# A change to a kernel

A Trainium2 kernel in Tile. Each change is traced through the code before it is run; then its result is given, and at the end why.

## The inputs

From the reference program:

~~~python
D_MODEL = 1024
BATCH = 1
SEQ = 256
DEPTH = 2
DEC_BATCH = 1
DEC_SEQ = 1024
PAST_LEN = 256
GRID_W = 64
POOL_WINDOWS = (2, 4, 8, 16)
N_POOL_GROUPS = len(POOL_WINDOWS)
POOL_WIDTH = D_MODEL // 4
POOL_GROUP = POOL_WIDTH // N_POOL_GROUPS
ATTN_WIDTH = D_MODEL // 2
N_HEADS = 4
V_DIM = ATTN_WIDTH // N_HEADS
QK_DIM = V_DIM // 2
Q_BLOCK = 128
ROPE_BASE = 10000.0
ROPE_AXIS_DIM = QK_DIM // 2
CHUNK = 128
SGU_WIDTH = D_MODEL // 4
SGU_GROUPS = 4
SGU_GROUP_DIM = SGU_WIDTH // SGU_GROUPS
QK_WIDTH = N_HEADS * 2 * QK_DIM
IN_WIDTH = POOL_WIDTH + 2 * QK_WIDTH + ATTN_WIDTH + 2 * SGU_WIDTH
MIX_WIDTH = POOL_WIDTH + ATTN_WIDTH + SGU_WIDTH
SPLITS = (POOL_WIDTH, POOL_WIDTH + QK_WIDTH, POOL_WIDTH + 2 * QK_WIDTH,
          POOL_WIDTH + 2 * QK_WIDTH + ATTN_WIDTH)
D_FF = -(-8 * D_MODEL // (3 * 256)) * 256
N_MOD = 6
EPS = 1e-6
kernel_name = "hybrid_pool_diffattn_sgu_prefix_dit_step"
~~~

The reference program's inputs, by name, type and shape:

~~~text
x_prompt: float32 [1, 256, 1024]
x_sample: float32 [1, 1024, 1024]
cache_k: float32 [1, 2, 256, 4, 128]
cache_v: float32 [1, 2, 256, 4, 128]
c: float32 [1, 1024]
c_ctx: float32 [1024]
norm1_g: float32 [2, 1024]
w_ada: float32 [2, 1024, 6144]
b_ada: float32 [2, 6144]
w_in: float32 [2, 1024, 2304]
w_pool: float32 [2, 4, 64, 64]
pool_scale: float32 [2, 256]
lam_q1: float32 [2, 64]
lam_k1: float32 [2, 64]
lam_q2: float32 [2, 64]
lam_k2: float32 [2, 64]
subln_g: float32 [2, 128]
sgu_norm_g: float32 [2, 256]
w_sgu: float32 [2, 4, 128, 128]
b_sgu: float32 [2, 4, 128]
w_out: float32 [2, 1024, 1024]
norm2_g: float32 [2, 1024]
w_ffn_in: float32 [2, 1024, 5632]
w_ffn_out: float32 [2, 2816, 1024]
final_g: float32 [1024]
~~~

## The kernel

This version passes the check below.

~~~python
import math
from contextlib import ExitStack
import numpy as np
import concourse.bass as bass
import concourse.bacc as bacc
import concourse.tile as tile
from concourse import mybir
from concourse.bass_utils import run_bass_kernel_spmd
F32 = mybir.dt.float32
F32R = mybir.dt.float32r
AF = mybir.ActivationFunctionType
ALU = mybir.AluOpType
AX = mybir.AxisListType
PSUM = bass.MemoryType.PSUM
DRAM = bass.MemoryType.DRAM
P = 128
D = 1024
KD = D // P
DEPTH = 2
SEQ = 256
DEC = 1024
T = SEQ + DEC
PAST = 256
NH = 4
DFF = 2816
NF = DFF // P
NKEY = PAST + DEC
GRID_W = 64
EPS = 1e-6
CH = ((0, 256), (256, 512), (768, 512))
COND = (0, 1, 1)
WINDOWS = (2, 4, 8, 16)
PADW = 8 + SEQ + 8 + DEC + 8
PADO = (8, 8 + SEQ + 8, 8 + SEQ + 8 + 512)
SWAP = [(i + 16) % 32 for i in range(32)]
C_N1, C_N2, C_NF = 0, 16, 32
C_ADA, C_PS, C_SUB, C_BS = 40, 136, 140, 142
C_IW, C_RT = 150, 152
NCOL = 152 + 2 * 16
def build(tc, d):
    nc = tc.nc
    V, S, G, PE = nc.vector, nc.scalar, nc.gpsimd, nc.tensor
    top = ExitStack()
    cp = top.enter_context(tc.tile_pool(name="cp", bufs=1))
    sm = top.enter_context(tc.tile_pool(name="sm", bufs=2))
    wp = top.enter_context(tc.tile_pool(name="wp", bufs=1))
    actp = top.enter_context(tc.tile_pool(name="actp", bufs=1))
    psb = top.enter_context(tc.tile_pool(name="psb", bufs=2, space=PSUM))
    dr = top.enter_context(tc.tile_pool(name="dr", bufs=1, space=DRAM))
    top.enter_context(tc.manual_schedule(engines={mybir.EngineType.PE}))
    uid = [0]
    def nm(s):
        uid[0] += 1
        return f"{s}_{uid[0]}"
    def opened(stack, name, **kw):
        return stack.enter_context(tc.tile_pool(name=nm(name), bufs=1, reuse_waits="tile", **kw))
    def psum(tag="b", pool=None):
        return (pool or psb).tile([P, 512], F32, tag=tag, name=nm("ps"))
    condr = cp.tile([P, KD, 2], F32, name="condr")
    nc.sync.dma_start(condr, d["condT"])
    cols = cp.tile([P, NCOL], F32, name="cols")
    nc.scalar.dma_start(cols, d["cols"])
    ident = cp.tile([P, P], F32, name="ident")
    nc.scalar.dma_start(ident, d["ident"])
    misc = cp.tile([P, 10], F32, name="misc")
    V.memset(misc[:, 0:2], 1.0 / D)
    V.memset(misc[:, 2:4], 1.0 / P)
    V.memset(misc[:, 4:5], EPS)
    V.memset(misc[:, 5:6], 0.0)
    ones_d, ones_e, epst, zerot = misc[:, 0:2], misc[:, 2:4], misc[:, 4:5], misc[:, 5:6]
    nlam = [misc[:, 6 + l:7 + l] for l in range(DEPTH)]
    subg = [misc[:, 8 + l:9 + l] for l in range(DEPTH)]
    mods = [cp.tile([P, 48, 2], F32, name=f"mod{l}") for l in range(DEPTH)]
    A1 = [cp.tile([P, KD, 2], F32, name=f"A1_{l}") for l in range(DEPTH)]
    A2 = [cp.tile([P, KD, 2], F32, name=f"A2_{l}") for l in range(DEPTH)]
    KS = [dr.tile([2, NH, P, SEQ + NKEY], F32R, name=f"KS{l}") for l in range(DEPTH)]
    QS = [dr.tile([2, NH, P, T], F32R, name=f"QS{l}") for l in range(DEPTH)]
    VS = [dr.tile([T, NH * P], F32, name=f"VS{l}") for l in range(DEPTH)]
    MS = [dr.tile([2, 4, P, T], F32R, name=f"MS{l}") for l in range(DEPTH)]
    XS = dr.tile([D, T], F32, name="XS")
    def ld(dst, src):
        nc.sync.dma_start(dst.bitcast(F32), src.bitcast(F32))
    def raw_slab(src):
        raw = wp.tile([P, 1024], F32, tag="raw", bufs=2, name=nm("raw"))
        nc.sync.dma_start(raw, src)
        return raw
    def split(hi, lo, src):
        S.copy(hi, src)
        V.tensor_sub(lo, src, hi.bitcast(F32))
    queue, ready = [], []
    def want(l):
        queue.extend(d["w_vuv"][l, 1, j] for j in range(4))
        queue.extend(d["w_in"][l, j] for j in range(2))
        queue.extend(d["w_vuv"][l, 0, j] for j in range(4))
        queue.extend(d["w_in"][l, 6 + h] for h in range(NH))
        queue.extend(d["w_in"][l, 2 + h] for h in range(NH))
        queue.extend(d["w_out"][l, m] for m in range(8))
        for f in range(NF + 1):
            if f < NF:
                queue.extend(d["w_fi"][l, f, i] for i in range(2))
            if f >= 2 and f % 2 == 0:
                queue.extend(d["w_fo"][l, (f - 2 + i) * P:(f - 1 + i) * P] for i in range(2))
    def fetch(n):
        while queue and len(ready) < n:
            raw = raw_slab(queue.pop(0))
            w = wp.tile([P, 2, 1024], F32R, tag="w", bufs=4, name=nm("w"))
            split(w[:, 0], w[:, 1], raw)
            ready.append(w)
    def load_w(n):
        fetch(4)
        return [ready.pop(0) for _ in range(n)]
    for l in range(DEPTH):
        want(l)
    def mm3(ps, ops):
        n = 3 * len(ops)
        i = 0
        for wh, wl, xh, xl in ops:
            for a, b in ((wl, xh), (wh, xl), (wh, xh)):
                PE.matmul(ps, lhsT=a, rhs=b, start=(i == 0), stop=(i == n - 1))
                i += 1
    def wslice(w, k):
        return w[:, 0, k * P:(k + 1) * P], w[:, 1, k * P:(k + 1) * P]
    def proj(ps, w, h):
        mm3(ps, [wslice(w, k) + (h[:, 0, k], h[:, 1, k]) for k in range(KD)])
    def act_tiles(nme, last=3):
        return [actp.tile([P, 2, KD, n], F32R, tag=f"act{c}", name=nm(nme))
                for c, (t0, n) in enumerate(CH[:last])]
    def rsqrt(r, t, v, eps, eps_col):
        S.activation(r, v, AF.Sqrt, bias=eps_col)
        V.reciprocal(r, r)
        V.scalar_tensor_tensor(t, in0=v, scalar=eps, in1=r, op0=ALU.add, op1=ALU.mult)
        V.scalar_tensor_tensor(t, in0=t, scalar=-0.5, in1=r, op0=ALU.mult, op1=ALU.mult)
        V.scalar_tensor_tensor(r, in0=t, scalar=1.5, in1=r, op0=ALU.add, op1=ALU.mult)
    def ada_first(pool):
        scond = pool.tile([P, KD, 32], F32, name="scond")
        V.memset(scond, 0.0)
        S.activation(scond[:, :, 0:2], condr, AF.Silu)
        ps = psum()
        for k in range(KD):
            for u in range(2):
                wt = pool.tile([P, 1024], F32, tag="adaw", bufs=5, name=nm("adaw"))
                nc.sync.dma_start(wt, d["w_ada0"][k * P:(k + 1) * P, u * 1024:(u + 1) * 1024])
                for i in range(2):
                    j = 2 * u + i
                    PE.matmul(ps[32 * j:32 * j + 32, :], lhsT=scond[:, k], rhs=wt[:, i * 512:(i + 1) * 512],
                              start=(k == 0), stop=(k == KD - 1), tile_position=(0, 32 * j))
        row = pool.tile([P, 512], F32, tag="nt", bufs=ntb[0], name=nm("adar"))
        S.copy(row, ps)
        pt = psb.tile([P, 4, 4, 32], F32, tag="b", name=nm("adat"))
        for t in range(4):
            PE.transpose(pt[:, t].rearrange("p a b -> p (a b)"), row[:, t * P:(t + 1) * P], ident)
        for q in range(2):
            V.tensor_add(mods[0][:, 0:16, q].rearrange("p (j t) -> p j t", t=4),
                         pt[:, :, :, q].rearrange("p t j -> p j t"),
                         cols[:, C_ADA:C_ADA + 16].rearrange("p (j t) -> p j t", t=4))
    def ada_cond(pool):
        condb = pool.tile([P, 2, D], F32, name=nm("condb"))
        nc.gpsimd.dma_start(condb, d["cond"].partition_broadcast(P))
        S.activation(condb, condb, AF.Silu)
        return condb
    def ada_row(l, j, condb):
        wt = raw_slab(d["w_adaT"][l, j])
        junk = psum()
        for q in range(2):
            acc = cols[:, C_ADA + l * 48 + j:C_ADA + l * 48 + j + 1]
            for u in range(2):
                o = mods[l][:, j, q:q + 1]
                V.tensor_tensor_reduce(
                    out=junk, in0=wt[:, u * 512:(u + 1) * 512], in1=condb[:, q, u * 512:(u + 1) * 512],
                    scale=1.0, scalar=acc, op0=ALU.mult, op1=ALU.add, accum_out=o)
                acc = o
    def gain(dst, l, col, g0):
        for q in range(2):
            V.scalar_tensor_tensor(
                dst[:, :, q], in0=mods[l][:, g0:g0 + KD, q], scalar=1.0,
                in1=cols[:, col:col + KD], op0=ALU.add, op1=ALU.mult)
    ntb = [2]
    class Norm:
        def __init__(self, tmp, acc, x, c):
            self.x, self.c, self.n = x, c, CH[c][1]
            self.acc, self.used = acc, set()
            self.tmp = lambda: tmp()[:, :self.n]
        def sq(self, k, eng):
            i = 0 if eng is G else 1
            if i not in self.used:
                self.used.add(i)
                S.activation(self.acc[i], self.x[:, k], AF.Square)
                return
            t = self.tmp()
            S.activation(t, self.x[:, k], AF.Square)
            eng.tensor_add(self.acc[i], self.acc[i], t)
        def sqs(self):
            for k in range(KD):
                self.sq(k, G if k in (0, 2, 5) else V)
        def stat(self):
            nt = self.n // P
            if len(self.used) == 2:
                V.tensor_add(self.acc[0], self.acc[0], self.acc[1])
            ps = psum()
            for i in range(nt):
                PE.transpose(ps[:, i * P:(i + 1) * P], self.acc[0][:, i * P:(i + 1) * P], ident)
            w = sm.tile([P, 3, 4], F32, tag="nst", name=nm("nst"))
            v, t = w[:, 0, :nt], w[:, 1, :nt]
            self.rs = w[:, 2, :nt]
            V.reduce_sum(t, ps[:, :self.n].rearrange("p (a b) -> p a b", b=P), axis=AX.X)
            V.tensor_scalar(v, t, 1.0 / D, EPS, op0=ALU.mult, op1=ALU.add)
            rsqrt(self.rs, t, v, 0.0, zerot)
        def rows(self):
            self.rb = psum()[:, :self.n]
            for i in range(self.n // P):
                PE.transpose(self.rb[:, i * P:(i + 1) * P], self.rs[:, i:i + 1].to_broadcast([P, P]), ident)
        def mod(self, h, l, Ag, sh0, ks=range(KD)):
            if ks[0] == 0:
                self.rows()
            q = COND[self.c]
            for k in ks:
                t = self.tmp()
                V.scalar_tensor_tensor(t, in0=self.x[:, k], scalar=Ag[l][:, k, q:q + 1], in1=self.rb,
                                       op0=ALU.mult, op1=ALU.mult)
                sh = mods[l][:, sh0 + k, q:q + 1]
                S.activation(h[:, 0, k], t, AF.Identity, bias=sh)
                V.scalar_tensor_tensor(h[:, 1, k], in0=t, scalar=sh, in1=h[:, 0, k].bitcast(F32),
                                       op0=ALU.add, op1=ALU.subtract)
    def norms(pool, xs, bufs=3):
        acc = pool.tile([P, 2, T], F32, tag="ft", bufs=bufs, name=nm("nacc"))
        def tmp():
            return pool.tile([P, 512], F32, tag="nt", bufs=ntb[0], name=nm("nt"))
        return [Norm(tmp, [acc[:, i, t0:t0 + n] for i in range(2)], xs[c], c) for c, (t0, n) in enumerate(CH)]
    def lam_setup(pool, l):
        lamv = pool.tile([P, 320], F32, tag="wsr", name=nm("lamv"))
        nc.gpsimd.dma_start(lamv[:, :256], d["lamv"][l].partition_broadcast(P))
        e = sm.tile([P, 2], F32, tag="le", name=nm("le"))
        for i in range(2):
            b = 2 * i * 64
            V.tensor_tensor_reduce(out=lamv[:, 256:], in0=lamv[:, b:b + 64], in1=lamv[:, b + 64:b + 128],
                                   scale=1.0, scalar=0.0, op0=ALU.mult, op1=ALU.add,
                                   accum_out=e[:, i:i + 1])
        S.activation(e, e, AF.Exp)
        li = 0.8 - 0.6 * math.exp(-0.3 * l)
        t = sm.tile([P, 1], F32, tag="lt", name=nm("lt"))
        V.tensor_sub(t, e[:, 0:1], e[:, 1:2])
        V.tensor_scalar(nlam[l], t, li, -1.0, op0=ALU.add, op1=ALU.mult)
        V.tensor_scalar_mul(subg[l], cols[:, C_SUB + l:C_SUB + l + 1], 1.0 - li)
    def scores(ps, kb, aq, m, q0, nkey, mid=None):
        for o in range(0, nkey, 512):
            if o == 1024 and mid:
                mid()
            n = min(512, nkey - o)
            for p in range(2):
                PE.matmul(ps[:, o:o + n], lhsT=aq[:, m, q0:q0 + P], rhs=kb[m][1 - p][:, o:o + n],
                          start=(p == 0), stop=(p == 1))
    def row_max(ps, st, m, nkey):
        V.reduce_max(st[:, m:m + 1], ps[:, :nkey], axis=AX.X, negate=True)
    def row_exp(E, ps, st, m, nkey):
        S.activation(E, ps[:, :nkey], AF.Exp, bias=st[:, m:m + 1], accum_out=st[:, 2 + m:3 + m])
    def combine(l, E, st):
        c = sm.tile([P, 2], F32, tag="ac", name=nm("ac"))
        V.reciprocal(c[:, 0:1], st[:, 3:4])
        V.scalar_tensor_tensor(c[:, 1:2], in0=st[:, 2:3], scalar=nlam[l], in1=c[:, 0:1],
                               op0=ALU.mult, op1=ALU.mult)
        V.scalar_tensor_tensor(E[0], in0=E[1], scalar=c[:, 1:2], in1=E[0], op0=ALU.mult, op1=ALU.add)
    def weigh(o, pt, vt, b, nb, nk):
        for i in range(nb):
            PE.matmul(o[:, :P], lhsT=pt[:, i * P:(i + 1) * P], rhs=vt(b + i),
                      start=(b + i == 0), stop=(b + i == nk - 1))
    def keep(pool, o, ps, ss):
        S.copy(o, ps[:, :P])
        j = pool.tile([P, P], F32, tag="oj", bufs=1, name=nm("oj"))
        S.activation(j, o, AF.Square, accum_out=ss)
    def out_scale(r, t, ss, s1):
        V.tensor_mul(t, s1, s1)
        V.tensor_scalar_mul(ss, ss, 1.0 / P)
        V.scalar_tensor_tensor(ss, in0=t, scalar=EPS, in1=ss, op0=ALU.mult, op1=ALU.add)
        rsqrt(r, t, ss, 0.0, zerot)
    def out_norm(l, o, r, hi, lo):
        ps = psum()
        for i in range(4):
            V.tensor_scalar_mul(o[:, i], o[:, i], r[:, i:i + 1])
            PE.transpose(ps[:, i * P:(i + 1) * P], o[:, i], ident)
        S.mul(hi, ps, subg[l])
        V.scalar_tensor_tensor(lo, in0=ps, scalar=subg[l], in1=hi.bitcast(F32), op0=ALU.mult, op1=ALU.subtract)
    def load_x(pools, src):
        out = []
        for c, (t0, n) in enumerate(CH):
            x = pools[c].tile([P, KD, n], F32, name=nm("x"))
            out.append((x, lambda x=x, t0=t0, n=n: nc.sync.dma_start(
                x, src[:, t0:t0 + n].rearrange("(k p) t -> p k t", p=P))))
        return [o[0] for o in out], [o[1] for o in out]
    xp = ExitStack()
    xpool = opened(xp, "xp")
    xs, go = load_x([xpool] * 3, d["xT"])
    go[1]()
    ns = norms(xpool, xs, 1)
    ns[1].sqs()
    hs = act_tiles("h1")
    ada_first(xpool)
    gain(A1[0], 0, C_N1, KD)
    ns[1].stat()
    ns[1].mod(hs[1], 0, A1, 0)
    uvw = load_w(4)
    go[0]()
    go[2]()
    ns[0].sqs()
    ns[2].sqs()
    hooks = {1: ns[0].stat, 2: lambda: ns[0].mod(hs[0], 0, A1, 0),
             4: ns[2].stat, 5: lambda: ns[2].mod(hs[2], 0, A1, 0)}
    for l in range(DEPTH):
        ab = ExitStack()
        ph = ExitStack()
        pas = ExitStack()
        pa = opened(pas, "pa", space=PSUM)
        def apsum():
            return pa.tile([P, 512], F32, tag="a", bufs=6, name=nm("pa"))
        def token_mm(w, c, i):
            ps = apsum()
            mm3(ps, [(hs[c][:, 0, k, i * P:(i + 1) * P], hs[c][:, 1, k, i * P:(i + 1) * P],
                      w[k // 2][:, 0, (k % 2) * 512:(k % 2 + 1) * 512],
                      w[k // 2][:, 1, (k % 2) * 512:(k % 2 + 1) * 512]) for k in range(KD)])
            return ps
        seq = (0, 1, 2) if l else (1, 0, 2)
        uv_order = [(c, i) for c in seq for i in range(CH[c][1] // P)]
        uv = {}
        for x in range(max(hooks) + 1):
            uv[uv_order[x]] = token_mm(uvw, *uv_order[x])
            if x in hooks:
                hooks[x]()
        xp.close()
        op = opened(ab, "op")
        ap = opened(ph, "ap")
        sub = ExitStack()
        gp = opened(sub, "gp")
        pp = opened(sub, "pp")
        cs = ExitStack()
        condb = ada_cond(opened(cs, "cb", side="right")) if l == 0 else None
        rows = list(range(2 * KD, 4 * KD)) if l == 0 else []
        def ada_some(n):
            for _ in range(min(n, len(rows))):
                ada_row(0, rows.pop(0), condb)
        sgg = gp.tile([P, 256], F32, name=nm("sgg"))
        nc.gpsimd.dma_start(sgg, d["sgu_g"][l].partition_broadcast(P))
        wsr = gp.tile([P, 4, P], F32, tag="wsr", name=nm("wsr"))
        nc.gpsimd.dma_start(wsr, d["w_sgu"][l])
        wsg = gp.tile([P, 2, 4, P], F32R, name=nm("wsg"))
        split(wsg[:, 0], wsg[:, 1], wsr)
        def stage(c, j, hl):
            t0, n = CH[c]
            for i in range(2):
                nc.gpsimd.dma_start(MS[l][i, j, :, t0:t0 + n], hl[:, i])
        gl, vn, vh = {}, {}, {}
        def uv_tile(c, i):
            if i == 0:
                gl[c] = gp.tile([P, 4, 512], F32, tag="gl", bufs=2, name=nm("gl"))
            ps = uv.pop((c, i)) if (c, i) in uv else token_mm(uvw, c, i)
            S.activation(gl[c][:, i], ps, AF.Gelu_apprx_tanh)
        def sgu_norm(c):
            nt = CH[c][1] // P
            g = gl[c]
            mv = sm.tile([P, 4, 2], F32, tag="smv", name=nm("smv"))
            for i in range(nt):
                bs = sm.tile([P, 6], F32, tag="sbs", name=nm("sbs"))
                V.bn_stats(bs, g[:, i, 256:512])
                V.bn_aggr(mv[:, i], bs)
            rs = sm.tile([P, 4], F32, tag="srs", name=nm("srs"))
            rt = sm.tile([P, 4], F32, tag="srt", name=nm("srt"))
            rsqrt(rs[:, :nt], rt[:, :nt], mv[:, :nt, 1], EPS, epst)
            vn[c] = gp.tile([P, 4, 256], F32, tag="vn", name=nm("vn"))
            for i in range(nt):
                V.tensor_scalar(vn[c][:, i], g[:, i, 256:512], mv[:, i, 0:1], rs[:, i:i + 1],
                                op0=ALU.subtract, op1=ALU.mult)
                G.tensor_mul(vn[c][:, i], vn[c][:, i], sgg)
            vh[c] = gp.tile([P, 2, 4, 256], F32R, tag="vh", name=nm("vh"))
            split(vh[c][:, 0, :nt], vh[c][:, 1, :nt], vn[c][:, :nt])
        def sgu_mix(c):
            nt = CH[c][1] // P
            for g in range(4):
                gs = slice(g * 64, (g + 1) * 64)
                ps = apsum().rearrange("p (a b) -> p a b", b=64)[:, :nt]
                mm3(ps, [(wsg[:, 0, g], wsg[:, 1, g], vh[c][:, 0, :nt, gs], vh[c][:, 1, :nt, gs])])
                V.scalar_tensor_tensor(vn[c][:, :nt, gs], in0=ps,
                                       scalar=cols[:, C_BS + l * 4 + g:C_BS + l * 4 + g + 1],
                                       in1=gl[c][:, :nt, gs], op0=ALU.add, op1=ALU.mult)
        def sgu_out(c):
            n = CH[c][1]
            for j in range(2):
                ps = apsum()
                for i in range(n // P):
                    PE.transpose(ps[:, i * P:(i + 1) * P], vn[c][:, i, j * P:(j + 1) * P], ident)
                ev = ap.tile([P, 2, 512], F32R, tag="ev", bufs=2, name=nm("ev"))[:, :, :n]
                split(ev[:, 0], ev[:, 1], ps[:, :n])
                stage(c, 2 + j, ev)
        px, psa, psb_ = {}, {}, {}
        def pool_proj(j, w, c):
            if c == 0:
                px[j] = pp.tile([P, PADW], F32, tag="xpd", name=nm("xpd"))
                G.memset(px[j], 0.0)
            ps = apsum()[:, :CH[c][1]]
            proj(ps, w, hs[c])
            S.copy(px[j][:, PADO[c]:PADO[c] + CH[c][1]], ps)
        halves = (slice(0, 64), slice(64, 128))
        def pool_sums(j):
            x = px[j]
            sa = psa[j] = pp.tile([P, PADW], F32, tag="sa", name=nm("sa"))
            sb = psb_[j] = pp.tile([P, PADW], F32, tag="sb", name=nm("sb"))
            V.tensor_add(sa[:, 1:PADW], x[:, 0:PADW - 1], x[:, 1:PADW])
            if j == 0:
                V.tensor_add(sb[64:, 2:PADW - 1], sa[64:, 1:PADW - 2], sa[64:, 3:PADW])
            else:
                V.tensor_add(sb[:, 2:PADW - 1], sa[:, 1:PADW - 2], sa[:, 3:PADW])
                V.tensor_add(sa[:, 4:PADW - 3], sb[:, 2:PADW - 5], sb[:, 6:PADW - 1])
                V.tensor_add(sb[64:, 8:PADW - 7], sa[64:, 4:PADW - 11], sa[64:, 12:PADW - 3])
            for half, s in zip(halves, (sa, sb)):
                rt = C_RT + j * 16
                for lo_, ln in ((PADO[0], SEQ), (PADO[1], DEC)):
                    V.tensor_mul(s[half, lo_:lo_ + 8], s[half, lo_:lo_ + 8], cols[half, rt:rt + 8])
                    V.tensor_mul(s[half, lo_ + ln - 8:lo_ + ln], s[half, lo_ + ln - 8:lo_ + ln],
                                 cols[half, rt + 8:rt + 16])
                V.scalar_tensor_tensor(s[half, 8:PADW - 8], in0=s[half, 8:PADW - 8],
                                       scalar=cols[half, C_IW + j:C_IW + j + 1],
                                       in1=x[half, 8:PADW - 8], op0=ALU.mult, op1=ALU.subtract)
        def pool_out(j, c):
            n = CH[c][1]
            scl = cols[:, C_PS + l * 2 + j:C_PS + l * 2 + j + 1]
            hl = ap.tile([P, 2, 512], F32R, tag="ev", bufs=2, name=nm("ph"))[:, :, :n]
            for half, s in zip(halves, (psa[j], psb_[j])):
                split(hl[half, 0], hl[half, 1], s[half, PADO[c]:PADO[c] + n])
            def fin():
                ps = apsum()[:, :n]
                mm3(ps, [(wpl[:, 0, j], wpl[:, 1, j], hl[:, 0], hl[:, 1])])
                ev = ap.tile([P, 2, 512], F32R, tag="ev", bufs=2, name=nm("ev"))[:, :, :n]
                S.mul(ev[:, 0], ps, scl)
                V.scalar_tensor_tensor(ev[:, 1], in0=ps, scalar=scl, in1=ev[:, 0].bitcast(F32),
                                       op0=ALU.mult, op1=ALU.subtract)
                stage(c, j, ev)
            return fin
        ca, cb, cc = seq
        n0 = len(uv)
        for x in range(n0):
            uv_tile(*uv_order[x])
        sgu_norm(ca)
        for x in range(n0, 10):
            uv_tile(*uv_order[x])
            if x == 6:
                lam_setup(gp, l)
                wpr = gp.tile([P, 2, P], F32, tag="wsr", name=nm("wpr"))
                nc.gpsimd.dma_start(wpr, d["w_pool"][l])
                wpl = gp.tile([P, 2, 2, P], F32R, name=nm("wpl"))
                split(wpl[:, 0], wpl[:, 1], wpr)
            ada_some(1)
            if x == 7:
                sgu_mix(ca)
            if x == 8:
                sgu_out(ca)
                sgu_norm(cb)
        w = load_w(1)[0]
        pool_proj(0, w, 0)
        pool_proj(0, w, 1)
        sgu_mix(cb)
        pool_proj(0, w, 2)
        sgu_out(cb)
        sgu_norm(cc)
        pool_sums(0)
        ada_some(1)
        w = load_w(1)[0]
        pool_proj(1, w, 0)
        pool_proj(1, w, 1)
        ada_some(1)
        sgu_mix(cc)
        for h in range(NH):
            ckr = gp.tile([P, PAST], F32, tag="wsr", name=nm("ckr"))
            nc.gpsimd.dma_start(ckr, d["ckT"][l, h])
            ckh = gp.tile([P, 2, PAST], F32R, tag="ckh", name=nm("ckh"))
            split(ckh[:, 0], ckh[:, 1], ckr)
            for i in range(2):
                nc.gpsimd.dma_start(KS[l][i, h, :, SEQ:SEQ + PAST], ckh[:, i])
        pool_proj(1, w, 2)
        sgu_out(cc)
        vw = load_w(4)
        nt_done = 0
        for c, (t0, n) in enumerate(CH):
            for i in range(n // P):
                ps = token_mm(vw, c, i)
                vt = ap.tile([P, 512], F32, tag="vt", bufs=2, name=nm("vt"))
                S.copy(vt, ps)
                nc.gpsimd.dma_start(VS[l][t0 + i * P:t0 + (i + 1) * P], vt)
                if c == 0:
                    nc.gpsimd.dma_start(d["nv"][l, i * P:(i + 1) * P], vt)
                if nt_done < 6:
                    if nt_done >= 1 and nt_done <= 3:
                        fin()
                    if nt_done < 3:
                        fin = pool_out(0, nt_done)
                    if nt_done == 3:
                        pool_sums(1)
                if nt_done >= 6:
                    if nt_done >= 7:
                        fin()
                    if nt_done < 9:
                        fin = pool_out(1, nt_done - 6)
                nt_done += 1
                ada_some(1)
        ada_some(len(rows))
        cs.close()
        sub.close()
        qp = opened(ph, "qp")
        kx = ExitStack()
        kp = opened(kx, "kp", side="right")
        cos = qp.tile([P, DEC], F32, name=nm("cos"))
        nc.sync.dma_start(cos, d["cos"])
        sin = qp.tile([P, DEC], F32, name=nm("sin"))
        nc.sync.dma_start(sin, d["sin"])
        def qk_evict(ps, h, c, isq):
            t0, n = CH[c]
            sc = 0.125 if isq else 1.0
            ev = ap.tile([P, 2, 512], F32R, tag="ev", bufs=2, name=nm("ev"))[:, :, :n]
            if c == 0:
                if not isq:
                    kr = ap.tile([P, 512], F32, tag="vt", bufs=2, name=nm("kr"))[:, :n]
                    S.copy(kr, ps)
                    nc.gpsimd.dma_start(d["nk"][l, h], kr)
                src = ps
            else:
                o = t0 - SEQ
                src = qp.tile([P, 512], F32, tag="qc", bufs=2, name=nm("qc"))
                V.tensor_mul(src, ps, cos[:, o:o + n])
                sh = qp.tile([P, 512], F32, tag="qs", bufs=2, name=nm("qs"))
                V.stream_shuffle(sh, ps, mask=SWAP)
                V.tensor_mul(sh, sh, sin[:, o:o + n])
                V.tensor_add(src, src, sh)
            S.mul(ev[:, 0], src, sc)
            V.scalar_tensor_tensor(ev[:, 1], in0=src, scalar=sc, in1=ev[:, 0].bitcast(F32),
                                   op0=ALU.mult, op1=ALU.subtract)
            for i in range(2):
                if isq:
                    nc.gpsimd.dma_start(QS[l][i, h, :, t0:t0 + n], ev[:, i])
                else:
                    k0 = 0 if c == 0 else PAST + t0
                    nc.gpsimd.dma_start(KS[l][i, h, :, k0:k0 + n], ev[:, i])
        def load_kb(pool, h, k0, n, tag, bufs):
            kb = []
            for m in range(2):
                row = []
                for i in range(2):
                    t = pool.tile([P, n], F32R, tag=tag, bufs=bufs, name=nm("kb"))
                    for r in range(2):
                        ld(t[r * 64:(r + 1) * 64], KS[l][i, h, m * 64:(m + 1) * 64, k0:k0 + n])
                    row.append(t)
                kb.append(row)
            return kb
        def load_q(h, t0):
            aq = kp.tile([P, 2, 256], F32R, tag="aq", bufs=2, name=nm("aq"))
            for m in range(2):
                for i in range(2):
                    ld(aq[i * 64:(i + 1) * 64, m], QS[l][i, h, m * 64:(m + 1) * 64, t0:t0 + 256])
            return aq
        cx = ExitStack()
        cxp = opened(cx, "cx")
        o_ctx = op.tile([P, 8, P], F32, tag="o", name=nm("o"))
        st_ctx = op.tile([P, 8, 4], F32, tag="st", name=nm("st"))
        var = op.tile([P, 2, NH, 8], F32, tag="var", name=nm("var"))
        rinv = op.tile([P, 2, NH, 8], F32, tag="rinv", name=nm("rinv"))
        vtmp = op.tile([P, 2, NH, 8], F32, tag="vtmp", name=nm("vtmp"))
        def ctx_scores(h):
            kb = load_kb(cxp, h, 0, SEQ, "kbp", 8)
            aq = load_q(h, 0)
            vp = cxp.tile([P, 2, P], F32, tag="vp", bufs=2, name=nm("vp"))
            nc.sync.dma_start(vp, VS[l][0:SEQ, h * P:(h + 1) * P].rearrange("(a p) e -> p a e", p=P))
            Es = []
            for i in range(2):
                Et = cxp.tile([P, 2, SEQ], F32, tag="E", bufs=3, name=nm("E"))
                E = [Et[:, m] for m in range(2)]
                sp = apsum()
                st = st_ctx[:, 2 * h + i]
                for m in range(2):
                    scores(sp[:, m * SEQ:], kb, aq, m, i * P, SEQ)
                for m in range(2):
                    row_max(sp[:, m * SEQ:], st, m, SEQ)
                    row_exp(E[m], sp[:, m * SEQ:], st, m, SEQ)
                combine(l, E, st)
                Es.append(E)
            return Es, vp
        def ctx_pv(h, Es, vp):
            for i in range(2):
                tp = psum()
                for x in range(2):
                    PE.transpose(tp[:, x * P:(x + 1) * P], Es[i][0][:, x * P:(x + 1) * P], ident)
                pt = cxp.tile([P, SEQ], F32, tag="pt", bufs=2, name=nm("pt"))
                S.copy(pt, tp[:, :SEQ])
                o = psum()
                weigh(o, pt, lambda a: vp[:, a], 0, 2, 2)
                keep(cxp, o_ctx[:, 2 * h + i], o, var[:, 0, 0, 2 * h + i:2 * h + i + 1])
        mix = [None] * 3
        def mix_tile(c):
            mix[c] = actp.tile([P, 2, KD, CH[c][1]], F32R, tag=f"act{c}", name=nm("mix"))
        def ctx_out(b):
            dst = [mix[0][:, i, 2 + 2 * b:4 + 2 * b].rearrange("p k n -> p (k n)") for i in range(2)]
            out_norm(l, o_ctx[:, b * 4:b * 4 + 4], rinv[:, 0, 0, b * 4:b * 4 + 4], *dst)
        def qk_step(ws, isq, c, h, ps):
            ps = ps[:, :CH[c][1]]
            proj(ps, ws[h], hs[c])
            if c == 2:
                fetch(h + 1)
            qk_evict(ps, h, c, isq)
        ws = load_w(4)
        for c in range(3):
            for h in range(NH):
                qk_step(ws, False, c, h, apsum())
        ws = load_w(4)
        for h in range(NH):
            qk_step(ws, True, 0, h, apsum())
        for h in range(NH):
            qk_step(ws, True, 1, h, apsum())
            if h:
                ctx_pv(h - 1, *pend)
            pend = ctx_scores(h)
        qk_step(ws, True, 2, 0, apsum())
        ctx_pv(NH - 1, *pend)
        qk_step(ws, True, 2, 1, apsum())
        mix_tile(0)
        out_scale(rinv[:, 0, 0], vtmp[:, 0, 0], var[:, 0, 0], st_ctx[:, :, 2])
        cx.close()
        pas.close()
        ph2 = ExitStack()
        ep = opened(kx, "ep", side="right")
        sps = opened(kx, "sps", space=PSUM)
        boxes = {}
        def open_rest():
            ph.close()
            boxes["bo"] = opened(ab, "bo")
            boxes["bp"] = opened(ph2, "bp")
            mix_tile(1)
            mix_tile(2)
        o_all = []
        stt = op.tile([P, NH, 8, 4], F32, tag="stt", name=nm("stt"))
        man = ExitStack()
        man.enter_context(tc.manual_schedule())
        tiles = {}
        def piece(j, stg):
            if j not in tiles:
                return
            T_ = tiles[j]
            vg = lambda a: T_["box"]["vt"][a // 5][:, a % 5]
            i, st = T_["i"], T_["st"][:, T_["i"]]
            if stg[0] == "t":
                b = int(stg[1])
                T_["tp", b] = psum()
                for x in range(min(4, 10 - 4 * b)):
                    PE.transpose(T_["tp", b][:, x * P:(x + 1) * P],
                                 T_["E"][0][:, (4 * b + x) * P:(4 * b + x + 1) * P], ident)
            elif stg[0] == "c" and stg != "comb":
                b = int(stg[1])
                n = min(4, 10 - 4 * b) * P
                T_["pt", b] = boxes["bp"].tile([P, 512], F32, tag="pt", bufs=3, name=nm("pt"))
                S.copy(T_["pt", b][:, :n], T_["tp", b][:, :n])
            elif stg[0] == "v":
                b = int(stg[1])
                if b == 0:
                    T_["po"] = psum()
                weigh(T_["po"], T_["pt", b], vg, 4 * b, min(4, 10 - 4 * b), 10)
            elif stg == "out":
                keep(boxes["bp"], T_["box"]["o"][:, i], T_["po"], var[:, 1, T_["h"], i:i + 1])
                del tiles[j]
            elif stg[0] == "s":
                m = int(stg[1])
                T_["S", m] = sps.tile([P, 1536], F32, tag=stg, bufs=1, name=nm("S"))
                scores(T_["S", m], T_["kb"], T_["aq"], m, (i % 2) * P, NKEY,
                       (lambda: piece(j - 2, "t1")) if m == 1 and (j < 8 or j % 8) else None)
            elif stg[0] == "m":
                row_max(T_["S", int(stg[1])], st, int(stg[1]), NKEY)
            elif stg[0] == "e":
                m = int(stg[1])
                T_["E"].append(ep.tile([P, NKEY], F32, tag=f"E{m}", bufs=3 - 2 * m, name=nm("E")))
                row_exp(T_["E"][m], T_["S", m], st, m, NKEY)
            elif stg == "comb":
                combine(l, T_["E"], st)
        NQ = 8 * NH
        mix_ld = [(c, y) for c in range(3) for y in range(4)]
        for j in range(NQ + 3):
            if j < NQ:
                h, i = divmod(j, 8)
                if i == 0:
                    aq = load_q(h, SEQ)
                    kb = load_kb(kp, h, SEQ, NKEY, "kb", 5)
                    box = {}
                elif i % 2 == 0:
                    aq = aq_next
                if i % 2 and i < 7:
                    aq_next = load_q(h, SEQ + (i + 1) * P)
                if (j and i == 0) or j == 2:
                    if j == 2:
                        open_rest()
                    bp = boxes["bp"]
                    vt = box["vt"] = [bp.tile([P, 5, P], F32, tag="vt", bufs=3, name=nm("vt")) for _ in range(2)]
                    hc = slice(h * P, (h + 1) * P)
                    for x, n, src in ((0, 2, d["cv"][l, :, hc]), (2, 3, VS[l][SEQ:SEQ + 3 * P, hc]),
                                      (5, 5, VS[l][SEQ + 3 * P:, hc])):
                        nc.gpsimd.dma_start(vt[x // 5][:, x % 5:x % 5 + n],
                                            src.rearrange("(a p) e -> p a e", p=P))
                    box["o"] = boxes["bo"].tile([P, 8, P], F32, tag="o", bufs=NH - 1, name=nm("o")) \
                        if h < NH - 1 else op.tile([P, 8, P], F32, tag="o", name=nm("o"))
                    o_all.append(box["o"])
                if j > 2 and mix_ld:
                    c, y = mix_ld.pop(0)
                    t0, n = CH[c]
                    for x in range(2):
                        nc.gpsimd.dma_start(mix[c][:, x, (0, 1, 6, 7)[y]].bitcast(F32),
                                            MS[l].bitcast(F32)[x, y, :, t0:t0 + n])
                tiles[j] = dict(h=h, i=i, kb=kb, aq=aq, box=box, st=stt[:, h], E=[])
            new = j < NQ and j % 8 == 0 and j > 0
            piece(j, "s0")
            piece(j, "m0")
            piece(j - 1, "e1")
            piece(j - 3, "v2")
            piece(j - 3, "out")
            piece(j - 2, "t0")
            piece(j - 2, "c0")
            piece(j - 1, "comb")
            if new or j >= NQ:
                piece(j - 2, "t1")
                piece(j - 2, "c1")
                piece(j, "e0")
                piece(j - 2, "v0")
                piece(j, "s1")
                piece(j, "m1")
            else:
                piece(j, "s1")
                piece(j - 2, "c1")
                piece(j, "e0")
                piece(j, "m1")
                piece(j - 2, "v0")
            piece(j - 2, "t2")
            piece(j - 2, "c2")
            piece(j - 2, "v1")
            if j < 2:
                qk_step(ws, True, 2, 2 + j, psum())
                ctx_out(j)
        man.close()
        ph2.close()
        kx.close()
        xp = ExitStack()
        fs = ExitStack()
        fps = opened(fs, "fps", space=PSUM)
        xs, go = load_x([opened(xp, f"x{c}", side="right") for c in range(3)], d["xT"] if l == 0 else XS)
        for g in go:
            g()
        def fpsum(n):
            return fps.tile([P, 512], F32, tag="f", bufs=6, name=nm("f"))[:, :n]
        def add_x(c, m, ps, g0):
            V.scalar_tensor_tensor(xs[c][:, m], in0=ps, scalar=mods[l][:, g0 + m, COND[c]:COND[c] + 1],
                                   in1=xs[c][:, m], op0=ALU.mult, op1=ALU.add)
        def w_out(c, m, w):
            ps = fpsum(CH[c][1])
            proj(ps, w, mix[c])
            add_x(c, m, ps, 2 * KD)
        out_scale(rinv[:, 1], vtmp[:, 1], var[:, 1], stt[:, :, :, 2])
        def mix_out(c, h):
            b = c - 1
            out_norm(l, o_all[h][:, b * 4:b * 4 + 4], rinv[:, 1, h, b * 4:b * 4 + 4],
                     mix[c][:, 0, 2 + h], mix[c][:, 1, 2 + h])
        ws = load_w(4)
        for m in range(4):
            w_out(0, m, ws[m])
            mix_out(1 + m // 2, 2 * (m % 2))
            mix_out(1 + m // 2, 2 * (m % 2) + 1)
        ab.close()
        fp = opened(xp, "fp")
        ntb[0] = 5 if l else 3
        rows2 = []
        if l == 0:
            condb = ada_cond(opened(xp, "cb", side="right"))
            rows2 = [(0, j) for j in range(4 * KD, 6 * KD)] + [(1, j) for j in range(6 * KD)]
        def ada_next(n):
            for _ in range(min(n, len(rows2))):
                ada_row(*rows2.pop(0), condb)
        for c in (1, 2):
            for m in range(4):
                w_out(c, m, ws[m])
                if c == 2:
                    fetch(m + 1)
                ada_next(1)
        ws = load_w(4)
        ns = norms(fp, xs)
        h2 = act_tiles("h2")
        for c in range(3):
            for m in range(4):
                w_out(c, 4 + m, ws[m])
                if c == 2:
                    fetch(m + 1)
                if c == 0:
                    ns[c].sq(m, G)
                    if m == 3:
                        ns[c].sq(4, G)
                else:
                    ns[c].sq(2 * m, G)
                    ns[c].sq(2 * m + 1, V)
                    if c == 1 and m == 0:
                        for k in range(5, KD):
                            ns[0].sq(k, V)
                        if l == 0:
                            gain(A2[0], 0, C_N2, 4 * KD)
                    if m == 1:
                        ns[c - 1].stat()
                    if m == 2:
                        ns[c - 1].mod(h2[c - 1], l, A2, 3 * KD)
        def ft_tile():
            return fp.tile([P, 2, T], F32R, tag="ft", bufs=3, name=nm("ft"))
        def gate_up(w, ft, c):
            t0, n = CH[c]
            pg = fpsum(n)
            proj(pg, w[0], h2[c])
            pu = fpsum(n)
            proj(pu, w[1], h2[c])
            sg = fp.tile([P, 512], F32, tag="nt", bufs=ntb[0], name=nm("sg"))[:, :n]
            S.activation(sg, pg, AF.Silu)
            V.tensor_mul(sg, sg, pu)
            split(ft[:, 0, t0:t0 + n], ft[:, 1, t0:t0 + n], sg)
            ada_next(1)
        def ffn_in():
            w, ft = load_w(2), ft_tile()
            for c in range(3):
                gate_up(w, ft, c)
            return ft
        def ffn_out(f0, fts):
            ws = load_w(2)
            last = f0 == NF - 2
            seq = (0, 1, 2) if l + 1 < DEPTH else (1, 2, 0)
            order = [(c, m) for c in seq for m in range(KD)] if last else \
                    [(c, m) for m in range(KD) for c in range(3)]
            if last:
                nn = norms(fp, xs)
                hn = act_tiles("h1", 2) if l + 1 < DEPTH else None
                room = actp.tile([P, 16, 512], F32, tag="act2", name=nm("room"))
                turn = [0]
                def tmp():
                    turn[0] += 1
                    return room[:, turn[0] % 16]
                for x in range(2 if l + 1 < DEPTH else 3):
                    nn[x].tmp = lambda n=nn[x]: tmp()[:, :n.n]
            for c, m in order:
                t0, n = CH[c]
                ps = fpsum(n)
                mm3(ps, [wslice(ws[i], m) + (fts[i][:, 0, t0:t0 + n], fts[i][:, 1, t0:t0 + n])
                         for i in range(2)])
                add_x(c, m, ps, 5 * KD)
                if last:
                    nn[c].sq(m, V if m >= 6 else G)
                    if c != seq[0]:
                        pn = nn[seq[seq.index(c) - 1]]
                        if m == 2:
                            pn.stat()
                        if m >= 4:
                            pre = {0: 2, 1: 1}.get(pn.c, 2)
                            finish(pn, hn, range((m - 4) * pre, (m - 3) * pre))
            return (nn, hn) if last else None
        def finish(n, hn, ks, l=l, fp=fp):
            t0, w = CH[n.c]
            if l + 1 < DEPTH:
                if ks[0] == 0:
                    nc.sync.dma_start(XS[:, t0:t0 + w].rearrange("(k p) t -> p k t", p=P), n.x)
                    if n.c == 2:
                        hn.append(actp.tile([P, 2, KD, w], F32R, tag="act2", name=nm("h1")))
                n.mod(hn[n.c], l + 1, A1, 0, ks)
                return
            if ks[0] == 0:
                n.rows()
            for k in ks:
                t = n.x[:, k]
                V.scalar_tensor_tensor(t, in0=t, scalar=cols[:, C_NF + k:C_NF + k + 1], in1=n.rb,
                                       op0=ALU.mult, op1=ALU.mult)
                nc.sync.dma_start(d["yT"][k * P:(k + 1) * P, t0:t0 + w], t)
        ws = load_w(4)
        fts = [ft_tile(), ft_tile()]
        for c in range(3):
            for i in range(2):
                gate_up(ws[2 * i:2 * i + 2], fts[i], c)
                if (c, i) == (0, 1):
                    ns[2].stat()
                if (c, i) == (1, 0):
                    ns[2].mod(h2[2], l, A2, 3 * KD)
        for f in range(2, NF, 2):
            nxt = ffn_in()
            ffn_out(f - 2, fts)
            fts = [nxt, ffn_in()]
        if l + 1 < DEPTH:
            ada_next(len(rows2))
            gain(A1[l + 1], l + 1, C_N1 + 8, KD)
            gain(A2[l + 1], l + 1, C_N2 + 8, 4 * KD)
        nn, hn = ffn_out(NF - 2, fts)
        fs.close()
        if l + 1 < DEPTH:
            hs = hn
            uvw = load_w(4)
            finish(nn[1], hn, range(4, KD))
            hooks = {1: nn[2].stat, 2: lambda f=finish, n=nn[2], h=hn: f(n, h, range(KD))}
        else:
            finish(nn[1], hn, range(4, KD))
            nn[0].stat()
            finish(nn[0], None, range(KD))
            xp.close()
    top.close()
def rope_tables():
    n_rows = DEC // GRID_W
    rows = np.repeat(np.arange(n_rows), GRID_W).astype(np.float32)
    colsv = np.tile(np.arange(GRID_W), n_rows).astype(np.float32)
    inv = (1.0 / (10000.0 ** (np.arange(0, 32, 2, dtype=np.float32) / 32))).astype(np.float32)
    cos = np.zeros((P, DEC), np.float32)
    sin = np.zeros((P, DEC), np.float32)
    for p in range(P):
        r = p % 64
        pos = rows if r < 32 else colsv
        a = (pos * inv[r % 16]).astype(np.float32)
        cos[p] = np.cos(a)
        sin[p] = np.sin(a) * (-1.0 if (r % 32) < 16 else 1.0)
    return cos, sin
def pool_consts():
    iw = np.zeros((P, 2), np.float32)
    rt = np.zeros((P, 2, 16), np.float32)
    t = np.arange(SEQ)
    for g, w in enumerate(WINDOWS):
        cnt = np.clip(t + w - w // 2, 0, SEQ) - np.clip(t - w // 2, 0, SEQ)
        j, o = g // 2, (g % 2) * 64
        iw[o:o + 64, j] = 1.0 / w
        rt[o:o + 64, j, :8] = w / cnt[:8]
        rt[o:o + 64, j, 8:] = w / cnt[-8:]
    return iw, rt
def host_inputs(i):
    a = {k: np.asarray(v) for k, v in i.items()}
    f = lambda v: np.ascontiguousarray(v, dtype=np.float32)
    o = {}
    o["xT"] = f(np.concatenate([a["x_prompt"][0], a["x_sample"][0]], 0).T)
    o["cond"] = f(np.stack([a["c_ctx"], a["c"][0]], 0))
    o["condT"] = f(np.stack([a["c_ctx"], a["c"][0]], 1).reshape(KD, P, 2).transpose(1, 0, 2))
    o["w_ada0"] = f(a["w_ada"][0][:, :2048])
    o["w_adaT"] = f(a["w_ada"].transpose(0, 2, 1).reshape(DEPTH, 48, P, D))
    def kt(w):
        w = w.reshape(DEPTH, KD, P, -1, P)
        return f(w.transpose(0, 3, 2, 1, 4).reshape(DEPTH, -1, P, D))
    wi = a["w_in"]
    o["w_in"] = kt(np.concatenate([wi[:, :, :1280]], 2))
    vuv = wi[:, :, 1280:2304].reshape(DEPTH, 4, 2, P, 2, 512)
    o["w_vuv"] = f(vuv.transpose(0, 4, 1, 3, 2, 5).reshape(DEPTH, 2, 4, P, D))
    o["w_out"] = kt(a["w_out"])
    fi = a["w_ffn_in"].reshape(DEPTH, KD, P, 2, NF, P)
    o["w_fi"] = f(fi.transpose(0, 4, 3, 2, 1, 5).reshape(DEPTH, NF, 2, P, D))
    o["w_fo"] = f(a["w_ffn_out"])
    wpl = np.zeros((DEPTH, P, 2, P), np.float32)
    for g in range(4):
        s = (g % 2) * 64
        wpl[:, s:s + 64, g // 2, s:s + 64] = a["w_pool"][:, g]
    o["w_pool"] = wpl
    o["w_sgu"] = f(a["w_sgu"].transpose(0, 3, 1, 2))
    o["sgu_g"] = f(a["sgu_norm_g"])
    o["ckT"] = f(a["cache_k"][0].transpose(0, 2, 3, 1))
    o["cv"] = f(a["cache_v"][0].reshape(DEPTH, PAST, NH * P))
    o["lamv"] = f(np.stack([a["lam_q1"], a["lam_k1"], a["lam_q2"], a["lam_k2"]], 1).reshape(DEPTH, -1))
    cols = np.zeros((P, NCOL), np.float32)
    pc = lambda v, n: v.reshape(n, P).T
    for l in range(DEPTH):
        cols[:, C_N1 + 8 * l:C_N1 + 8 * l + 8] = pc(a["norm1_g"][l], 8)
        cols[:, C_N2 + 8 * l:C_N2 + 8 * l + 8] = pc(a["norm2_g"][l], 8)
        cols[:, C_ADA + 48 * l:C_ADA + 48 * l + 48] = pc(a["b_ada"][l], 48)
        cols[:, C_PS + 2 * l:C_PS + 2 * l + 2] = pc(a["pool_scale"][l], 2)
        cols[:, C_SUB + l] = a["subln_g"][l]
        cols[:, C_BS + 4 * l:C_BS + 4 * l + 4] = a["b_sgu"][l].T
    cols[:, C_NF:C_NF + 8] = pc(a["final_g"], 8)
    iw, rt = pool_consts()
    cols[:, C_IW:C_IW + 2] = iw
    cols[:, C_RT:C_RT + 32] = rt.reshape(P, 32)
    o["cols"] = cols
    o["ident"] = np.eye(P, dtype=np.float32)
    o["cos"], o["sin"] = rope_tables()
    return o
OUTS = {"yT": (D, T), "nk": (DEPTH, NH, P, SEQ), "nv": (DEPTH, SEQ, NH * P)}
def kernel(**inputs):
    arrays = host_inputs(inputs)
    nc = bacc.Bacc("TRN2", target_bir_lowering=False, num_devices=1)
    d = {}
    for k, v in arrays.items():
        d[k] = nc.dram_tensor(k, v.shape, F32, kind="ExternalInput").ap()
    for k, s in OUTS.items():
        d[k] = nc.dram_tensor(k, s, F32, kind="ExternalOutput").ap()
    with tile.TileContext(nc) as tc:
        build(tc, d)
    nc.finalize()
    r = run_bass_kernel_spmd(nc, [arrays], core_ids=[0]).results[0]
    y = np.asarray(r["yT"]).T
    nk = np.asarray(r["nk"]).transpose(0, 3, 1, 2)[None]
    nv = np.asarray(r["nv"]).reshape(1, DEPTH, SEQ, NH, P)
    return (np.ascontiguousarray(y[None, :SEQ]), np.ascontiguousarray(y[None, SEQ:]),
            np.ascontiguousarray(nk), np.ascontiguousarray(nv))
~~~

## The check

Each version is built for the chip and then run in the instruction-level simulator with its race detector on. The run must end, and the outputs must be finite and agree with the reference within bounds. A version can fail by a data race, a semaphore race, a deadlock, NaN or inf, wrong values, a read of memory that it has not written, or a refusal by the build. The simulator fills memory that was never written with NaN and refuses most reads of bytes that still belong to an earlier tile. Tile gives a tile its slot at its first write; tiles of one tag take their slots in the order in which the code first writes them, while other ready work may be reordered; a deadlock over slots is found when the kernel is built.

## Change 1, to the kernel above

~~~diff
--- before.py
+++ after.py
@@ -845,11 +845,14 @@
                     nn[c].sq(m, V if m >= 6 else G)
                     if c != seq[0]:
                         pn = nn[seq[seq.index(c) - 1]]
-                        if m == 2:
+                        if m == 3:
                             pn.stat()
-                        if m >= 4:
-                            pre = {0: 2, 1: 1}.get(pn.c, 2)
-                            finish(pn, hn, range((m - 4) * pre, (m - 3) * pre))
+                        if m >= 5:
+                            pre = 3 if pn.c == 0 else 1
+                            finish(pn, hn, range((m - 5) * pre, min(KD, (m - 4) * pre)))
+                    elif m == 0:
+                        warm = sm.tile([P, 1], F32, tag="lt", name=nm("warm"))
+                        S.activation(warm, nn[c].acc[0][:, 0:1], AF.Sqrt)
             return (nn, hn) if last else None
         def finish(n, hn, ks, l=l, fp=fp):
             t0, w = CH[n.c]
@@ -889,10 +892,10 @@
         if l + 1 < DEPTH:
             hs = hn
             uvw = load_w(4)
-            finish(nn[1], hn, range(4, KD))
+            finish(nn[1], hn, range(3, KD))
             hooks = {1: nn[2].stat, 2: lambda f=finish, n=nn[2], h=hn: f(n, h, range(KD))}
         else:
-            finish(nn[1], hn, range(4, KD))
+            finish(nn[2], hn, range(3, KD))
             nn[0].stat()
             finish(nn[0], None, range(KD))
             xp.close()
~~~

### Trace

1. The diff, hunk by hunk.
 - Hunk 1, in the `last` branch of `ffn_out`: `pn.stat()` moves from m == 2 to m == 3. The slices of `finish` move from m >= 4 to m >= 5, with `pre = 3 if pn.c == 0 else 1` and an upper bound clamped to KD = 8.
 - Hunk 1, new `elif m == 0`: a [128, 1] tile `warm` in `sm`, tag "lt", is written by a ScalarE Sqrt that reads column 0 of `nn[c].acc[0]`.
 - Hunk 2, l = 0: the tail becomes `finish(nn[1], hn, range(3, KD))`.
 - Hunk 2, l = 1: the tail changes its object as well as its range, from `finish(nn[1], hn, range(4, KD))` to `finish(nn[2], hn, range(3, KD))`.

2. The new read of `acc[0]`. Does anything write it first? The `elif` pairs with `if c != seq[0]`, so it runs only for c == seq[0], and at m = 0. Just above it stands `nn[c].sq(m, V if m >= 6 else G)`. With m = 0 the engine is G, so i = 0, `used` is empty, and `S.activation(self.acc[i], self.x[:, k], AF.Square)` writes all n columns of `acc[0]`. This is so for nn[0] at l = 0 and for nn[1] at l = 1. Both operands are SBUF fp32 and the input is a square, so Sqrt gives a finite value. The later G add into `acc[0]` is a write after this read, which Tile tracks. The line `self.used.add(i)` with its Square closes the point.

3. The slot of `warm`. Tag "lt" has two slots of one fp32 column, and `lam_setup` uses it through `t`, read at once by `V.tensor_scalar(nlam[l], t, ...)`. `warm` has no reader, so nothing holds its slot beyond its own write. The Trainium skill's page on ScalarE says a function of another table set costs a table load, which the compiler back end places; that concerns time only.

4. The l = 0 trips, seq = (0, 1, 2).
 - c = 1, pn = nn[0], pre = 3: m = 3 runs stat; m = 5 gives range(0, 3); m = 6 gives range(3, 6); m = 7 gives range(6, min(8, 9)) = range(6, 8). All eight k are covered.
 - c = 2, pn = nn[1], pre = 1: m = 5, 6, 7 give k = 0, 1, 2. The tail's `range(3, KD)` gives 3 to 7. All eight are covered.
 - nn[2] is left to `hooks`, entries 1 and 2, over `range(KD)`.
 So every slice of `hn` for layer 1 is written before its matmuls read it.

5. The first slice must have ks[0] == 0, since that triggers `self.rows()` and the store to XS. At m = 5 the range starts at 0 for each pn, and `rs` comes from stat at m = 3. The order holds.

6. PSUM tag "b", two slots. At l = 0 the calls are nn[0].stat, nn[0].rows, nn[1].stat, nn[1].rows. nn[0].rb has its last reader at c = 1, m = 7, before nn[1].stat at c = 2, m = 3. nn[1].rb stays live into the tail, and nn[2].stat comes only in a hook, after the tail, where the other slot is free anyway. No cycle over slots shows.

7. The temporary tile `room` (tag "act2", 16 slices). nn[0] and nn[1] draw slices from it at l = 0, the last in the tail. The h1 tile of tag "act2" is first written in hook 2, after the tail. The slot change therefore follows every use.

8. The l = 1 trips, seq = (1, 2, 0).
 - c = 1 is first, so nothing is finished; `warm` is issued.
 - c = 2, pn = nn[1], pre = 1 because pn.c = 1: m = 5, 6, 7 give k = 0, 1, 2.
 - c = 0, pn = nn[2], pre = 1 because pn.c = 2: m = 5, 6, 7 give k = 0, 1, 2. The old table gave 2 here through `.get(pn.c, 2)`, which covered all eight.

9. The l = 1 tail. `finish(nn[2], hn, range(3, KD))` gives nn[2] k = 3 to 7, so nn[2] is complete. `nn[0].stat()` and `finish(nn[0], None, range(KD))` complete nn[0]. Does anything give nn[1] its k = 3 to 7? The old tail did so for k = 4 to 7, and it is the line replaced. No other call of `finish` has nn[1] at l = 1: `finish(nn[1], hn, range(3, KD))` stands under `if l + 1 < DEPTH`.

10. What those calls would have written. In `finish` at l = 1 the only store is `nc.sync.dma_start(d["yT"][k * P:(k + 1) * P, t0:t0 + w], t)`. For chunk 1, CH gives t0 = 256, n = 512. So rows 384 to 1023 of `yT`, columns 256 to 767, have no writer: 640 x 512 elements. `d["yT"]` is an ExternalOutput, written nowhere else in the kernel.

11. What the host receives. `y = np.asarray(r["yT"]).T` returns columns SEQ onward as the sample output, so 512 of its 1024 tokens lack channels 384 to 1023. Memory never written is filled with NaN in the simulator, so this block comes out as NaN. If the output buffer were zeroed beforehand, it would be finite and wrong. No device instruction reads these bytes, so a refused read inside the kernel does not arise from them.

12. Could an earlier fault come first at l = 1? PSUM calls are nn[1].stat, nn[1].rows, nn[2].stat, nn[2].rows, nn[0].stat, nn[0].rows. nn[1].rb now ends its life at c = 2, m = 7, before nn[2].stat, and nn[2].rb ends in the tail before nn[0].rows, with a free slot beside it for nn[0].stat. The in-place scaling of `n.x[:, k]` touches a chunk whose `sq` reads are already behind it in the tracked order. No race, deadlock or build refusal is visible.

13. Weighing. The omission in step 9 is certain on every schedule, and nothing met earlier fails. The build and run are expected to end, with NaN in the sample output from the unwritten block of `yT`; finite wrong values are the second possibility, should the output buffer start from zero.

Verdict before the run: it produces NaN or inf (chance of passing: 3 in 100).

### Result

The version produced NaN or inf.

~~~text
output 0 (1, 256, 1024): relative error 2.908e-06 (under 2e-2 is asked for); farthest at (0, 204, 194): -8.23259449005127 for -8.232685089111328
output 1 (1, 1024, 1024): relative error nan (under 2e-2 is asked for); farthest at (0, 0, 384): nan for 2.495941162109375; 327680 of 1048576 elements are not finite
output 2 (1, 2, 256, 4, 128): relative error 1.562e-06 (under 2e-2 is asked for); farthest at (0, 1, 213, 2, 51): -1.7614641189575195 for -1.7615039348602295
output 3 (1, 2, 256, 4, 128): relative error 1.566e-06 (under 2e-2 is asked for); farthest at (0, 1, 42, 0, 5): -3.5018882751464844 for -3.5019326210021973
~~~

## Trying a fix

Step 9 found this fault: at layer 1 `nn[1]` loses k = 3 to 7. Output 1's first NaN at (0, 0, 384) and its 327680 non-finite elements are 640 x 512. `pre` must give 3 to the chunk `seq[0]`, which no tail call completes.

~~~diff
--- before.py
+++ after.py
@@ -849,5 +849,5 @@
                             pn.stat()
                         if m >= 5:
-                            pre = 3 if pn.c == 0 else 1
+                            pre = 3 if pn.c == seq[0] else 1
                             finish(pn, hn, range((m - 5) * pre, min(KD, (m - 4) * pre)))
                     elif m == 0:
~~~

At l = 0 `seq[0]` is 0, so nothing changes. At l = 1 `nn[1]` takes the ranges (0, 3), (3, 6), (6, 8) and is complete before `nn[2].stat`; `nn[2]` takes 0 to 2 and the tail 3 to 7. No tile is added, and the tag "b" lifetimes stay ordered. The remaining risk is a second fault in the moved calls or `warm`, which the first run did not show; outputs 0, 2 and 3 were right. Chance of passing: 96 in 100.

The patched version passed the check.

The run confirms that with `pre = 3 if pn.c == seq[0] else 1` all four outputs come within bounds; the patched version was not run on a chip. The patch cures the fault: each chunk gets all eight k at both layers. It gives up only the slices of one k for `nn[1]` at layer 1 and keeps the new tail call. `warm` and the later `stat` passed only together with the rest. Adding `finish(nn[1], hn, range(3, KD))` to the layer 1 tail would also supply the missing k; that was not run.

## Why change 1 failed

The rule comes from the code: at layer 1 only `finish` stores to `yT`, one DMA per k, so each chunk needs all of k = 0 to 7. Before the change, `pre` of 1 gave chunk 1 its first four and the tail call `finish(nn[1], hn, range(4, KD))` the rest.

A chip would be harmed as well: no DMA writes those bytes, so the host would read whatever the buffer held (not run).

The trace in hindsight. The forecast before the first run was right. Step 9 decided it, by asking who gives nn[1] its k = 3 to 7 once the tail names nn[2]; steps 10 and 11 gave the block, and the result agrees. It also settles step 11's doubt: the buffer was not zeroed beforehand. The trace named no second fault, and the pass of the patched version shows none, which agrees with the closings of steps 2 to 7 and 12.

To carry over. When a change re-cuts work into slices shared between a loop and a tail call, list the covered indices for every chunk in every layer branch. Where a tail call switches to another object, find who now does the old object's remainder.
